# Two-layer transformer with mixed attention, convolution, gating and seven-product feed-forward

A Trainium2 kernel in Tile, and a series of changes to it. Each change is traced through the code, then its result is given.

The kernel keeps the residual stream feature-major, as eight blocks of 128 features by 768 tokens, and runs a mixer phase and a feed-forward phase per layer. The operands that `fm` takes are split into a high and a low part, and `fm` issues three matmuls per 128-row step and column range into PSUM, while ScalarE, VectorE and GpSimd evacuate, normalise and combine. Most feed-forward blocks use a seven-product scheme on token and feature halves, fed by weight units that `layer_feeds` lists in the order in which they are consumed. A clock in Python, `self.now`, advances in `fm`, and generators in `self.fast` issue their next instructions when their time is due, which fixes the written order of interleaved work. Buffers come from tagged pools with a fixed number of slots, and the framework derives the semaphores from the tile accesses.

## The kernel

This version passes the check below. Parts that the changes do not touch are left out, as marked.

~~~python
import math
from contextlib import ExitStack, contextmanager
import numpy as np
import concourse.bass as bass
import concourse.tile as tile
from concourse import mybir
F32 = mybir.dt.float32
F32R = mybir.dt.float32r
I32 = mybir.dt.int32
AF = mybir.ActivationFunctionType
ALU = mybir.AluOpType
AX = mybir.AxisListType
DEPTH = 2
EPS = 1e-6
BIG = 1e30
NS, NP = 512, 256
NT = NS + NP
SEQS = ((0, 4), (4, 2))
GATE_ORDER = (2, 1, 3, 0)
NFF = 22
FF_PLAIN = 2
HALF = NT // 2
FF_SEQ = (("u", 0), ("u", 1), ("u", 2), ("u", 3), ("d", 0, 2), ("u", 4), ("u", 5), ("u", 6), ("d", 2, 4), ("u", 7),
          ("u", 8), ("u", 9), ("u", 10), ("d", 6, 4), ("u", 11), ("u", 12), ("u", 13), ("u", 14), ("d", 10, 4),
          ("u", 15), ("u", 16), ("u", 17), ("u", 18), ("u", 19), ("d", 14, 2), ("u", 20), ("u", 21), ("d", 16, 2),
          ("d", 18, 4))
MC = {}
FC = {}
HC = {}
def _table(dst, items):
    o = 0
    for name, n in items:
        dst[name] = (o, n)
        o += n
    return o
N_MC = _table(MC, (("conv_w", 62), ("conv_b", 2), ("cln_g", 2), ("cln_b", 2), ("sgu_b", 4), ("gcq", 2), ("gckv", 1), ("mrow", 64), ("drow", 32), ("mcol", 2), ("dcol", 2)))
N_FC = _table(FC, (("an", 8), ("fn", 8), ("fw", 132), ("fb", 44)))
N_HC = _table(HC, (("ident", 128), ("qs", 1), ("m0", 256), ("m2s", 128), ("m1p", 128), ("m2p", 128),
                   ("dc0", 48), ("ds0", 48), ("dc1", 48), ("ds1", 48), ("mc", 96), ("ms", 96)))
N_HK = N_HC - 384
def fm_units(w):
    K, M = w.shape
    a = w.reshape(K // 512, 4, 128, M // 128, 128).transpose(3, 0, 2, 1, 4)
    return a.reshape(M // 128, K // 512, 128, 512)
def layer_units(i, l):
    w_in = i["w_in"][l]
    out = []
    def tok(w):
        for k in range(w.shape[0] // 128):
            out.append(w[128 * k:128 * k + 128])
    def pair(w):
        K, M = w.shape
        a = w.reshape(K // 256, 2, 128, M).transpose(0, 2, 1, 3).reshape(K // 256, 128, 2 * M)
        out.extend(a)
# ... lines 55 to 64 left out
    for b in GATE_ORDER:
        fg = fm_units(w_in[:, 3744 + 1024 * b:3744 + 1024 * b + 1024])
        fo = wo[b].reshape(2, 128, 4, 2, 128).transpose(2, 1, 3, 0, 4).reshape(4, 128, 512)
        for m in range(8):
            out.extend(fg[m])
            if m % 2 == 0:
                out.append(fo[m // 2])
    fw = fm_units(i["w_out"][l])
    for m in range(8):
# ... lines 74 to 88 left out
def rope_np(pos, dims, theta):
    inv = np.exp(np.float32(-math.log(theta)) * np.arange(0, dims, 2, dtype=np.float32) / np.float32(dims))
    ang = pos.astype(np.float32)[:, None] * inv.astype(np.float32)[None, :]
    return np.cos(ang).astype(np.float32), np.sin(ang).astype(np.float32)
def host_consts():
    c = np.zeros((128, N_HC), np.float32)
    def put(name, a):
        o, n = HC[name]
        c[:, o:o + n] = a.reshape(128, n)
# ... lines 98 to 118 left out
def layer_consts(i, l):
    c = np.zeros((128, N_MC), np.float32)
    f = np.zeros((128, N_FC), np.float32)
    def put(dst, tab, name, a):
        o, n = tab[name]
        dst[:, o:o + n] = np.broadcast_to(a, (128, n)) if a.ndim == 1 else a.reshape(128, n)
    def col(a):
        return a.reshape(-1, 128).T
    put(c, MC, "conv_w", i["conv_w"][l].T.reshape(2, 128, 31).transpose(1, 0, 2))
    put(c, MC, "conv_b", col(i["conv_b"][l]))
    put(c, MC, "cln_g", col(i["conv_ln_g"][l]))
    put(c, MC, "cln_b", col(i["conv_ln_b"][l]))
    put(c, MC, "sgu_b", i["sgu_b_s"][l].T)
    put(c, MC, "gcq", col(i["mla_g_cq"][l]))
    put(c, MC, "gckv", col(i["mla_g_ckv"][l]))
    mq, dq = [np.stack([i[n + "_qn"][l], i[n + "_kn"][l]]) for n in ("mla_g", "dil_g")]
    put(c, MC, "mrow", mq[:, 64:96].reshape(-1))
# ... lines 136 to 141 left out
    put(c, MC, "dcol", dcol.reshape(128, 2))
    put(f, FC, "an", col(i["attn_norm"][l]))
    put(f, FC, "fn", col(i["ffn_norm"][l]))
    put(f, FC, "fw", i["ffn_conv_w"][l].T.reshape(44, 128, 3).transpose(1, 0, 2))
    put(f, FC, "fb", col(i["ffn_conv_b"][l]))
    uq = i["mla_w_uq"][l].reshape(2, 128, 384).transpose(1, 0, 2).reshape(128, 768)
    ukv = i["mla_w_ukv"][l].reshape(128, 4, 2, 64).transpose(0, 2, 1, 3).reshape(128, 512)
    sln = np.broadcast_to(np.concatenate([i["sgu_ln_g"][l], i["sgu_ln_b"][l]]), (128, 512))
    ws = i["sgu_w_s"][l].transpose(2, 0, 1).reshape(128, 512)
    return c, f, np.concatenate([uq, ukv, sln, ws], axis=1)
class Feed:
    def __init__(self, out, a, b=None, name=None, eng=None, done=(), last=0):
        self.out, self.a, self.b, self.name, self.eng = out, a, b, name, eng
        self.done, self.last = done, last
def layer_feeds(l, widths):
    n = len(widths)
    n_ff = sum(4 if x[0] == "u" else 2 * x[2] for x in FF_SEQ)
    out, late = [], []
    pool, dve = (lambda nc: nc.gpsimd), (lambda nc: nc.vector)
    def plain(u):
        return Feed("raw", u, done=(u,), last=u)
    u = l * n
    out += [plain(u + i) for i in range(n - n_ff)]
    u += n - n_ff
    for step in FF_SEQ:
        if step[0] == "d" or step[1] < FF_PLAIN:
            c = 2 * step[2] if step[0] == "d" else 4
            new = [plain(u + i) for i in range(c)]
            out += new[:1] + late + new[1:]
            late = []
            u += c
            continue
        a11, a12, a21, a22 = range(u, u + 4)
        s1, s2, s4 = (f"s{x}_{u}" for x in (1, 2, 4))
        out += [
            Feed("raw", a11, last=a11),
            Feed("sum", a21, a22, s1, pool, last=a22),
        ] + late + [
            Feed("sum", s1, a11, s2, dve, done=(s1,), last=a22),
            Feed("raw", a12, last=a12),
            Feed("sum", s2, a12, s4, pool, done=(s2, s4, a12), last=a22),
            Feed("in", a21, a11, None, dve, done=(a21, a11), last=a22),
        ]
        late = [plain(a22)]
        u += 4
    assert u == l * n + n and not late
    return out
class Units:
    def __init__(self, net, n, w):
        self.net, self.n, self.w, self.have = net, n, w, []
    def __len__(self):
        return self.n * (512 // self.w)
    def __getitem__(self, k):
        per = 512 // self.w
        while len(self.have) <= k // per:
            self.have.append(self.net.unit())
        hi, lo = self.have[k // per]
        o = self.w * (k % per)
        return hi[:, o:o + self.w], lo[:, o:o + self.w]
class Net:
    WB = 9
    RB = 9
    SB = 3
    NW = 25
    T_HI = 3.0
    T_SUM = 1.8
    T_LO = 0.7
    NB = 24
    def __init__(self, ctx, tc, depth, widths, xin, wu, mcd, fcd, mud, hcd, out):
# ... lines 211 to 213 left out
        def pool(name, **kw):
            return ctx.enter_context(tc.tile_pool(name=name, bufs=1, **kw))
# ... lines 216 to 219 left out
        self.n = 0
        self.now = 0.0
        self.fast, self.slow = [], []
        self.di = self.live = 0
        self.feeds = [f for l in range(depth) for f in layer_feeds(l, widths)]
# ... lines 225 to 228 left out
    def h(self, name):
        o, n = HC[name]
        return self.hc[:, o:o + n] if o < N_HK else self.rc[:, o - N_HK:o - N_HK + n]
    def m(self, name):
        o, n = MC[name]
        return self.mct[:, o:o + n]
    def f(self, name):
        o, n = FC[name]
        return self.fct[:, o:o + n]
    @contextmanager
    def phase(self, name, ns, nmm):
        with self.tc.tile_pool(name=name, bufs=1) as self.pm, \
                self.tc.tile_pool(name=name + "ps", bufs=1, space=bass.MemoryType.PSUM) as self.pps:
            self.ns, self.nmm = ns, nmm
            yield
    def nm(self, s):
        self.n += 1
        return f"{s}_{self.n}"
    def mm_ps(self):
        return self.pps.tile([128, 1024], F32, tag="mm", name=self.nm("mm"), bufs=self.nmm)
    def ps(self, shape=(128, 512)):
        return self.pps.tile(list(shape), F32, tag="ps", name=self.nm("ps"), bufs=8 - 2 * self.nmm)
    def st(self, n):
        return self.pc.tile([128, n], F32, tag=f"st{(n + 7) // 8}", name=self.nm("st"), bufs=8)
    def b(self, shape=(128, NT), dt=F32):
        return self.ph.tile(list(shape), dt, tag="b", name=self.nm("b"), bufs=self.NB)
    def s(self, n=512):
        return self.pm.tile([128, n], F32, tag="s", name=self.nm("s"), bufs=self.ns)
    def q(self, us):
        self.now += us
        self.pump()
        self.step(self.now)
    def step(self, t):
        for e in list(self.fast):
            while e[0] <= t:
# ... lines 264 to 268 left out
        if self.slow and self.slow[0][0] <= t:
# ... lines 270 to 272 left out
            except StopIteration:
                self.slow.pop(0)
                if self.slow:
                    self.slow[0][0] = self.now
    def go_fast(self, gen, delay=0.0):
        self.fast.append([self.now + delay, gen])
    def go(self, gen):
        e = [self.now, gen]
        self.slow.append(e)
        return e
    def drain_one(self):
        self.now = max(self.now, min(x[0] for x in self.fast))
        self.step(self.now)
    def drain(self, e=None):
        while (e in self.slow) if e is not None else (self.slow or self.fast):
            t = min([x[0] for x in self.fast] + [x[0] for x in self.slow[:1]])
            self.now = max(self.now, t)
            self.step(self.now)
# ... lines 291 to 304 left out
    def room(self, n, live=0):
        return 2 * (self.live + live) + len(self.raws) + len(self.sums) + n <= self.NW
    def w(self, n, name, dt=F32):
        return self.pw.tile([128, n], dt, tag="w", name=self.nm(name), bufs=self.NW)
# ... lines 309 to 317 left out
    def can_sum(self):
        if self.fs >= len(self.feeds):
            return False
        f = self.feeds[self.fs]
        return f.last < self.di and not (f.out == "sum" and (len(self.sums) >= self.SB or not self.room(1)))
    def t_due(self):
        return self.t_raw[self.feeds[self.fs].last] + self.T_HI
# ... lines 325 to 341 left out
    def put_hi(self):
        raw = self.src[self.fh]
        self.live += 1
        hi = self.w(raw.shape[1], "whi", F32R)
        self.nc.scalar.copy(hi, raw)
        self.hi[self.fh] = hi
        self.t_hi[self.fh] = self.now
        self.fh += 1
# ... lines 350 to 358 left out
    def unit(self):
# ... lines 360 to 368 left out
        return self.ready.pop(0)
    def units(self, n, w):
        return Units(self, n, w)
    def release(self):
        self.live -= 1
    def split(self, hi, lo, src, scale=1.0):
        nc = self.nc
        if isinstance(scale, float) and scale == 1.0:
            nc.scalar.copy(hi, src)
            nc.vector.tensor_sub(lo, src, hi.bitcast(F32))
        else:
            nc.scalar.activation(hi, src, AF.Identity, scale=scale)
            nc.vector.scalar_tensor_tensor(lo, src, scale, hi.bitcast(F32), op0=ALU.mult, op1=ALU.subtract)
    def fm(self, segs, wts, xs, rel=0, k0=0, more=False):
        nc = self.nc
        K = len(xs)
        us = 3 * sum(c1 - c0 for _, c0, c1 in segs) / 2400.0
        for k in range(K):
            wh, wl = wts[k0 + k]
            xh, xl = xs[k]
            for i, (w, x) in enumerate(((wh, xh), (wh, xl), (wl, xh))):
                for ap, c0, c1 in segs:
                    nc.tensor.matmul(ap, w, x[:, c0:c1], start=(k == 0 and i == 0 and not more),
                                     stop=(k == K - 1 and i == 2), skip_group_check=more)
            if rel and k % rel == rel - 1:
                self.release()
            self.q(us)
    def halves(self, p):
        return ((p[:, 0:HALF], 0, HALF), (p[:, 512:512 + HALF], HALF, NT))
    def full(self, p):
        return ((p[:, 0:NS], 0, NS), (p[:, NS:NT], NS, NT))
    def tr(self, out, x):
        self.nc.tensor.transpose(out, x, self.ident)
    def tm(self, outs, wts, rel=0):
        nc = self.nc
        n = outs[0][0].shape[-1]
# ... lines 405 to 413 left out
    def rsqrt(self, ms, n):
        r = self.st(n)
        self.nc.gpsimd.tensor_tensor(r, ms, self.mhalf[:, 0:n], op=ALU.pow)
        return r
    def norm_begin(self):
        t = self.pc.tile([128, NT], F32, tag="ssq", name=self.nm("ssq"))
        self.ssq = t
        self.rbc = t
        self.rt = {0: self.pc.tile([128, 8], F32, tag="rt0", name=self.nm("rt0"), bufs=2),
                   NS: self.pc.tile([128, 4], F32, tag="rt1", name=self.nm("rt1"), bufs=2)}
        self.xg = {0: [], NS: []}
        self.hs = [(self.ph.tile([128, NT], F32R, tag="hh", name=self.nm("hh"), bufs=8),
                    self.ph.tile([128, NT], F32R, tag="hl", name=self.nm("hl"), bufs=8)) for _ in range(8)]
# ... lines 427 to 440 left out
    def x_in(self, k, x, g, c0, c1):
        e = [self.now, self.x_gen(k, x, g, c0, c1)]
        self.xg[c0].append(e)
        e[0] += next(e[1])
        self.fast.append(e)
# ... lines 446 to 455 left out
    def sq_in(self, k, x, c0, c1):
        e = [self.now, self.sq_gen(k, x, c0, c1)]
        self.xg[c0].append(e)
        e[0] += next(e[1])
        self.fast.append(e)
    def hnorm_gen(self, c0, g):
# ... lines 462 to 469 left out
        nc.vector.tensor_scalar(ms, stp[:, 0:n], 1.0 / 1024, EPS, op0=ALU.mult, op1=ALU.add)
        del stp
        r = self.rsqrt(ms, n)
        yield 3.0
# ... lines 474 to 477 left out
        bc = self.ps()
        nc.tensor.matmul(bc[:, 0:HALF], self.ones, dg, start=True, stop=True)
        del dg
        yield 0.7
        cols = slice(c0, c0 + HALF)
        nc.scalar.copy(self.rbc[:, cols], bc[:, 0:HALF])
        del bc
        yield 0.5
        late = None
        for k in range(8):
            h = self.xs[k][:, cols]
            nc.vector.scalar_tensor_tensor(h, h, g[:, k:k + 1], self.rbc[:, cols], op0=ALU.mult, op1=ALU.mult)
            late = self.split_late(late, self.hs[k][0][:, cols], self.hs[k][1][:, cols], h)
            yield 1.1
        self.split_late(late)
    def hnorm(self, c0, delay, g):
        e = [self.now + delay, None, 0]
        e[1] = self.hnorm_gen(c0, g)
        self.nrm[c0] = e
        self.fast.append(e)
    def split_late(self, late, hi=None, lo=None, src=None):
        if hi is not None:
            self.nc.scalar.copy(hi, src)
        if late is not None:
            self.nc.vector.tensor_sub(late[1], late[2], late[0].bitcast(F32))
        return hi, lo, src
    def t_gen(self):
        nc = self.nc
        a, b = slice(0, HALF), slice(HALF, NT)
        x1, x2 = self.xs[0:4], self.xs[4:8]
        t12, t4 = [None] * 4, [None] * 4
        self.tx = {"T1": [], "T2": [], "T3": [], "T4": []}
        late = None
        for k in range(4):
            nc.vector.tensor_sub(x1[k][:, a], x1[k][:, a], x1[k][:, b])
            t12[k] = self.b(dt=F32R), self.b(dt=F32R)
            late = self.split_late(late, t12[k][0][:, a], t12[k][1][:, a], x1[k][:, a])
            self.tx["T1"].append(tuple(t[:, a] for t in t12[k]))
            yield 1.1
        for k in range(4):
            nc.vector.tensor_sub(x1[k][:, b], x2[k][:, b], x1[k][:, b])
            nc.vector.scalar_tensor_tensor(x2[k][:, b], x2[k][:, b], -1.0, x1[k][:, a], op0=ALU.mult, op1=ALU.subtract)
            late = self.split_late(late, t12[k][0][:, b], t12[k][1][:, b], x2[k][:, b])
            self.tx["T2"].append(tuple(t[:, b] for t in t12[k]))
            yield 1.7
        for k in range(4):
            nc.vector.scalar_tensor_tensor(x2[k][:, a], x2[k][:, b], -1.0, x2[k][:, a], op0=ALU.mult, op1=ALU.subtract)
            if k % 2 == 0:
                t4 = self.b(dt=F32R), self.b(dt=F32R)
            c = (a, b)[k % 2]
            late = self.split_late(late, t4[0][:, c], t4[1][:, c], x2[k][:, a])
            self.tx["T4"].append(tuple(t[:, c] for t in t4))
            yield 1.1
        self.split_late(late)
    def t3_gen(self):
        late = None
        b = slice(HALF, NT)
        for k in range(4):
            late = self.split_late(late, self.hs[k][0][:, b], self.hs[k][1][:, b], self.xs[k][:, b])
            self.tx["T3"].append(tuple(t[:, b] for t in self.hs[k]))
            yield 0.8
        self.split_late(late)
        self.xs = None
    def run_out(self, e, n=None):
        if any(x is e for x in self.fast):
            for dt in e[1]:
                if n is not None and e[2] >= n:
                    e[0] = self.now + dt
                    return
            self.fast = [x for x in self.fast if x is not e]
    def x_done(self, c0):
        for e in self.xg[c0]:
            self.run_out(e)
        self.xg[c0] = []
    def norm_gen(self, c0, dil, after, e):
        nc = self.nc
        n = 4 if c0 == 0 else 2
        self.x_done(c0)
        cols = [slice(c0 + 128 * t, c0 + 128 * t + 128) for t in range(n)]
        if dil:
            cols += [slice(c0 + t, c0 + 128 * n, n) for t in range(n)]
        stp = self.ps()
        for i, c in enumerate(cols):
            nc.tensor.matmul(stp[:, i:i + 1], self.ssq[:, c], self.ones[:, 0:1], start=True, stop=True)
        w = len(cols)
        ms = self.st(w)
        nc.vector.tensor_scalar(ms, stp[:, 0:w], 1.0 / 1024, EPS, op0=ALU.mult, op1=ALU.add)
# ... lines 565 to 572 left out
        bc = self.ps()
        nc.tensor.matmul(bc[:, 0:128 * n], self.ones, dg, start=True, stop=True)
        yield 0.5
        nc.scalar.copy(self.rbc[:, c0:c0 + 128 * n], bc[:, 0:128 * n])
    def norm(self, c0, dil, delay, after=5.5):
        e = [self.now + delay, None, 0]
        e[1] = self.norm_gen(c0, dil, after, e)
        self.nrm[c0] = e
        self.fast.append(e)
    def finish(self, c0, n=None):
        e = self.nrm.get(c0)
        if e and not (n is not None and e[2] >= n):
            self.run_out(e, n)
    def r_of(self, g, t):
        r, n, i = (self.rt[0], 4, t) if t < 4 else (self.rt[NS], 2, t - 4)
        i += n * int(g > 0)
        return r[:, i:i + 1]
    def bin_tiles(self):
        return [(self.b(dt=F32R), self.b(dt=F32R)) for _ in range(2)]
    def to_bin(self, b, src, t, scale=1.0):
        nc = self.nc
        p = self.ps([128, 2, 128])
        for f in range(2):
            self.tr(p[:, f, :], src[:, 128 * f:128 * f + 128])
        for f in range(2):
            self.split(b[f][0][:, 128 * t:128 * t + 128], b[f][1][:, 128 * t:128 * t + 128], p[:, f, :], scale)
# ... lines 599 to 607 left out
    def rope(self, eng, r, tab, t, nt, n):
        nc = self.nc
        shp = [128, 2 * nt, 4, 2 * n]
        w = self.pm.tile(shp, F32, tag="rt", name=self.nm("rt"), bufs=1)
# ... lines 612 to 648 left out
    def mla_sums(self, t, c):
        nc = self.nc
        j = self.s(256)
        nc.scalar.activation(j, c[:, 0:256], AF.Square, accum_out=self.css[:, t:t + 1])
        nc.scalar.activation(j[:, 0:128], c[:, 256:384], AF.Square, accum_out=self.css[:, 6 + t:7 + t])
        nc.scalar.activation(j[:, 128:160], c[:, 384:416], AF.Square, accum_out=self.kr[:, t:t + 1])
        yield 0.0
# ... lines 656 to 744 left out
    def mla_job(self, t0, n, t, hh, qkT, v, b, sh):
        nc = self.nc
        S = 128 * n
        e = {}
        def score():
            e["sc"] = sc = self.ps()
            nc.tensor.matmul(sc[:, 0:S], qkT[hh][:, 128 * t:128 * t + 128], qkT[4 + hh][:, 128 * t0:128 * t0 + S],
                             start=True, stop=True)
        def low():
            e["mn"] = mn = self.st(1)
            nc.vector.tensor_reduce(mn, e["sc"][:, 0:S], axis=AX.X, op=ALU.min)
        def expo():
            e["P"] = P = self.s(S)
            if hh == 0:
                sh["l"] = self.st(4)
            nc.scalar.activation(P, e.pop("sc")[:, 0:S], AF.Exp, bias=e["mn"], scale=-1.0,
                                 accum_out=sh["l"][:, hh:hh + 1])
        def turn():
            P = e.pop("P")
            e["pt"] = pt = self.ps()
            for kb in range(n):
                self.tr(pt[:, 128 * kb:128 * kb + 128], P[:, 128 * kb:128 * kb + 128])
        def copy():
            e["PT"] = PT = self.s(S)
            pt = e.pop("pt")
            if hh % 2:
                nc.scalar.copy(PT, pt[:, 0:S])
            else:
                nc.vector.tensor_copy(PT, pt[:, 0:S])
        def value():
            if hh == 0:
                sh["po"] = self.ps((128, 4, 64))
            PT = e.pop("PT")
            for kb in range(n):
                nc.tensor.matmul(sh["po"][:, hh, :], PT[:, 128 * kb:128 * kb + 128],
                                 v[(t0 + kb) // 3][:, (t0 + kb) % 3, 64 * hh:64 * hh + 64], start=(kb == 0),
                                 stop=(kb == n - 1))
        def done():
            if hh == 3:
                r = self.st(4)
                nc.vector.reciprocal(r, sh["l"])
                mo = self.pm.tile([128, 256], F32, tag="mo", name=self.nm("mo"), bufs=2)
# ... lines 787 to 791 left out
    def late_bin(self, b, o, t, scale=1.0):
        self.to_bin(b, o, t, scale)
        yield 0.0
    def dcols(self, g, t):
        if g == 0:
            return slice(128 * t, 128 * t + 128)
        if t < 4:
            return slice(t, NS, 4)
        return slice(NS + t - 4, NT, 2)
# ... lines 801 to 838 left out
    def dil_sum(self, sq, dst):
        self.nc.vector.tensor_reduce(dst, sq.rearrange("p (h d) -> p h d", h=8), axis=AX.X, op=ALU.add)
        yield 0.0
# ... lines 842 to 893 left out
    def dil_job(self, g, si, t0, n, i0, nt, par, qT, kT, v, vs, sh):
        nc = self.nc
        if g == 0:
            lo, hi = max(0, 128 * i0 - 64), min(128 * n, 128 * i0 + 192)
            mk = self.h("m0")[:, lo - 128 * i0 + 64:hi - 128 * i0 + 64]
            W = hi - lo
# ... lines 900 to 902 left out
        else:
            mk = self.h("m0")[:, 64:192] if (g, si) == (1, 0) else self.h(f"m{g}" + "sp"[si])
            W = 128
# ... lines 906 to 908 left out
        def score():
            if par == 0:
                sh["ot"] = ot = self.pm.tile([128, nt, 264], F32, tag="ot", name=self.nm("ot"), bufs=3)
# ... lines 912 to 918 left out
        def low():
            e["P"] = P = self.s(nt * 2 * W).rearrange("p (a w) -> p a w", a=nt * 2)
            nc.vector.tensor_add(P, e.pop("sc")[:, :, :, 0:W].rearrange("p t h w -> p (t h) w"),
                                 mk.unsqueeze(1).broadcast_to([128, nt * 2, W]))
            nc.vector.tensor_reduce(sh["om"][:, :, :, par], P.rearrange("p (t h) w -> p t h w", t=nt), axis=AX.X,
                                    op=ALU.min)
        def expo():
            P = e["P"]
            for x in range(nt):
                for y in range(2):
                    nc.scalar.activation(P[:, 2 * x + y, :], P[:, 2 * x + y, :], AF.Exp,
                                         bias=sh["om"][:, x, y, par:par + 1], scale=-1.0,
                                         accum_out=sh["ol"][:, x, y, par:par + 1])
        def turn():
            P = e.pop("P")
# ... lines 934 to 938 left out
            else:
                for y in range(4):
                    self.tr(pt[:, y, :], P[:, y, :])
        def copy():
            pt = e.pop("pt")
            e["PT"] = PT = self.s().rearrange("p (a q) -> p a q", a=4)
            if W == 192:
                for z, (a, c, _) in enumerate(blocks):
                    nc.vector.tensor_copy(PT[0:c - a, 2 * z:2 * z + 2, :], pt[0:c - a, 2 * z:2 * z + 2, :])
            else:
                nc.vector.tensor_copy(PT, pt)
        def value():
            PT = e.pop("PT")
# ... lines 952 to 964 left out
        def done():
            if par == 1:
                ot = sh["ot"]
                nc.scalar.copy(ot[:, :, 0:256].rearrange("p t (h d) -> p t h d", d=64), sh["po"])
                self.go_fast(self.dil_store(g, [t for t, _ in ts], ot), 1.0)
                sh.clear()
        return score, low, expo, turn, copy, value, done
    def dil_store(self, g, ts, ot):
        for x, t in enumerate(ts):
            self.nc.sync.dma_start(out=self.do[g, self.dcols(g, t), :], in_=ot[:, x, :])
        yield 0.0
    def dil_merge(self):
# ... lines 977 to 979 left out
        def load(t):
            mg, stt = self.b((128, 3, 256)), self.st(24)
            src = self.do[:, 128 * t:128 * t + 128, :].rearrange("g p c -> p g c")
            nc.sync.dma_start(out=mg, in_=src[:, :, 0:256])
            nc.sync.dma_start(out=stt.rearrange("p (g c) -> p g c", g=3), in_=src[:, :, 256:264])
            return mg, stt.rearrange("p (g c) -> p g c", g=3)
        cur = load(0)
        yield 3.0
        for t in range(6):
# ... lines 989 to 1002 left out
            L = self.st(4)
# ... lines 1004 to 1032 left out
    def conv_glu(self, hc, t, pa):
        self.nc.vector.scalar_tensor_tensor(hc, t, 1.0, pa[:, 0:NT], op0=ALU.add, op1=ALU.mult)
        self.nc.gpsimd.tensor_mul(hc, hc, self.rbc)
    def conv_post(self, hc):
# ... lines 1037 to 1081 left out
        for t0, n in SEQS:
            S = 128 * n
# ... lines 1084 to 1097 left out
    def sgu(self):
# ... lines 1099 to 1103 left out
        for t in range(0, 6, 2):
# ... lines 1105 to 1107 left out
            U, V = self.b((128, 2, 256)), self.b((128, 2, 256))
# ... lines 1109 to 1136 left out
    def sgu_mix(self, t, U, V, b):
# ... lines 1138 to 1151 left out
        for x in range(2):
            self.to_bin(b, y[:, 256 * x:256 * x + 256], t + x, 0.5)
            yield 0.5
    def gating(self, bi, first, last):
        nc = self.nc
        b = self.bins[bi]
        for m in range(8):
# ... lines 1159 to 1170 left out
            if first:
                self.acc.append(t)
                continue
            a = self.acc[m]
            nc.gpsimd.tensor_add(a, a, t)
            if last:
                hi, lo = self.b(dt=F32R), self.b(dt=F32R)
                self.mg.append((hi, lo))
                self.go_fast(self.late_split(hi, lo, a), 2.0)
                self.acc[m] = None
        self.bins[bi] = None
    def late_split(self, hi, lo, a):
        nc = self.nc
        nc.scalar.activation(hi, a, AF.Identity, scale=0.5)
        yield 1.2
        nc.vector.scalar_tensor_tensor(lo, a, 0.5, hi.bitcast(F32), op0=ALU.mult, op1=ALU.subtract)
        yield 0.0
    def x_update(self, ps, x, m, g, c0, c1):
        self.nc.vector.tensor_add(x[:, c0:c1], x[:, c0:c1], ps)
        for a, b in ((0, NS), (NS, NT)):
            if c0 <= a and b <= c1:
                self.x_in(m, x, g, a, b)
    LAG = 4
    def add_x(self, p, x, m):
        self.nc.vector.tensor_add(x.rearrange("p (a c) -> p a c", a=2), x.rearrange("p (a c) -> p a c", a=2),
                                  p.rearrange("p (a c) -> p a c", a=2)[:, :, 0:HALF])
    def save_x(self, m, x, c0, c1):
        self.nc.sync.dma_start(out=self.xsp[m, :, c0:c1], in_=x[:, c0:c1])
        yield 0.0
    def proj_out(self):
        nc = self.nc
        self.xs = []
        self.norm_begin()
        self.xg = {0: [], HALF: []}
        src = self.xin if self.l == 0 else self.xsp
        for m in range(8):
            x = self.b()
            nc.sync.dma_start(out=x, in_=src[m])
            self.xs.append(x)
        for m in range(8 - self.LAG):
            p = self.mm_ps()
            self.fm(self.halves(p), self.units(2, 128), self.mg, rel=4)
            self.add_x(p, self.xs[m], m)
            self.sq_in(m, self.xs[m], 0, HALF)
            self.sq_in(m, self.xs[m], HALF, NT)
            self.go_fast(self.save_x(m, self.xs[m], 0, NT), 2.0)
        jobs = [(m, self.units(2, 128)) for m in range(8 - self.LAG, 8)]
        for c0 in (0, HALF):
            for i, (m, us) in enumerate(jobs):
                if i % 2 == 0:
                    p = self.mm_ps()
                pp = p[:, 512 * (i % 2):512 * (i % 2) + HALF]
                self.fm(((pp, c0, c0 + HALF),), us, self.mg, 4 if c0 else 0)
                x = self.xs[m][:, c0:c0 + HALF]
                nc.vector.tensor_add(x, x, pp)
                self.sq_in(m, self.xs[m], c0, c0 + HALF)
                self.go_fast(self.save_x(m, self.xs[m], c0, c0 + HALF), 1.5)
            self.hnorm(c0, 3.0, self.f("fn"))
    def lagged(self, jobs, g, fin):
        self.drain()
        for c0, c1 in ((0, NS), (NS, NT)):
            for i, (m, us, xs, x, rel) in enumerate(jobs):
                if i % 2 == 0:
                    pp = self.mm_ps()
                p = pp[:, 512 * (i % 2):512 * (i % 2) + 512]
                self.fm(((p[:, 0:c1 - c0], c0, c1),), us, xs, rel if c0 else 0)
                self.x_update(p[:, 0:c1 - c0], x, m, g, c0, c1)
                fin(m, x, c0, c1)
            self.norm(c0, True, 4.5)
    def ffn_conv(self, u, z, col, c0, c1):
        nc = self.nc
        w = self.f("fw")
        n = c1 - c0
        nc.vector.scalar_tensor_tensor(u[:, c0 + 1:c1], z[:, 0:n - 1], w[:, 3 * col:3 * col + 1], u[:, c0 + 1:c1],
                                       op0=ALU.mult, op1=ALU.add)
        nc.vector.scalar_tensor_tensor(u[:, c0:c1 - 1], z[:, 1:n], w[:, 3 * col + 2:3 * col + 3], u[:, c0:c1 - 1],
                                       op0=ALU.mult, op1=ALU.add)
    def ffn_mid(self, u, z, col):
        self.nc.scalar.activation(u, z, AF.Identity, scale=self.f("fw")[:, 3 * col + 1:3 * col + 2],
                                  bias=self.f("fb")[:, col:col + 1])
    def ffn_u(self, u, z, col):
        self.ffn_mid(u, z, col)
        yield 1.3
        for c0, c1 in ((0, NS), (NS, NT)):
            self.ffn_conv(u, z[:, c0:c1], col, c0, c1)
    def plain_half(self, z, c0, w, rel=0):
        p = self.ps()
        self.fm(((p[:, 0:HALF], c0, c0 + HALF),), w, self.hs, rel)
        self.nc.scalar.copy(z[:, c0:c0 + HALF], p[:, 0:HALF])
    def ffn_plain(self):
        cols = [c + j for j in range(FF_PLAIN) for c in (0, NFF)]
        n = 3
        wts = [self.units(2, 128) for _ in cols]
        zs = [self.b() for _ in cols]
        self.finish(0)
        for w, z in zip(wts[:n], zs):
            self.plain_half(z, 0, w)
        self.finish(HALF)
        e = [self.now, self.t_gen()]
        self.fast.append(e)
        for w, z in zip(wts[:n], zs):
            self.plain_half(z, HALF, w, 4)
        for w, z in zip(wts[n:], zs[n:]):
            self.plain_half(z, HALF, w)
            if w is wts[-1]:
                self.run_out(e)
                e = [self.now, self.t3_gen()]
                self.fast.append(e)
            self.plain_half(z, 0, w, 4)
        self.run_out(e)
        for j in range(FF_PLAIN):
            self.go_fast(self.ffn_block(j, *zs[2 * j:2 * j + 2]), 1.0 + 9.0 * j)
    def ffn_block(self, j, z1, z2):
        u = []
        for z, col in ((z1, j), (z2, NFF + j)):
            u.append(self.s(NT))
            yield from self.ffn_u(u[-1], z, col)
            yield 2.5
        yield from self.ffn_glu(*u, z2, *self.ffn_g(j))
    def ffn_g(self, j):
        self.gs[j] = self.b(dt=F32R), self.b(dt=F32R)
        return self.gs[j]
    def ffn_seven(self, j):
        nc = self.nc
        a, b = slice(0, HALF), slice(HALF, NT)
        one = lambda x: [tuple(t[:, x] for t in h) for h in self.hs]
        b11, b21, b22 = one(a)[0:4], one(a)[4:8], one(b)[4:8]
        z1, z2 = self.s(NT), self.s(NT)
        def prod(p, xs, more=False):
            self.fm(((p[:, 0:HALF], 0, HALF),), self.units(1, 128), xs, 4, more=more)
        X = self.ps()
        prod(X, b11)
        nc.scalar.copy(z1[:, a], X[:, 0:HALF])
        Z = self.ps()
        prod(Z, self.tx["T1"])
        nc.scalar.activation(z2[:, b], Z[:, 0:HALF], AF.Identity, scale=-1.0)
        self.ffn_rest()
        prod(X, self.tx["T2"], True)
        nc.scalar.copy(z1[:, b], X[:, 0:HALF])
        Y = self.ps()
        prod(Y, b21)
        nc.vector.tensor_add(z1[:, a], z1[:, a], Y[:, 0:HALF])
        del Y
        prod(Z, b22, True)
        nc.vector.tensor_add(z1[:, b], z1[:, b], Z[:, 0:HALF])
        del Z
        prod(X, self.tx["T3"], True)
        nc.vector.tensor_sub(z2[:, b], z2[:, b], X[:, 0:HALF])
        u1 = self.s(NT)
        self.go_fast(self.ffn_u(u1, z1, j), 0.5)
        self.rest = (j, X, z2, u1)
    def ffn_rest(self):
        if self.rest is None:
            return
        j, X, z2, u1 = self.rest
        self.rest = None
        self.fm(((X[:, 0:HALF], 0, HALF),), self.units(1, 128), self.tx["T4"], 4, more=True)
        self.nc.scalar.activation(z2[:, 0:HALF], X[:, 0:HALF], AF.Identity, scale=-1.0)
        self.go_fast(self.ffn_last(j, u1, z2), 0.5)
    def ffn_last(self, j, u1, z2):
        u2 = self.s(NT)
        yield from self.ffn_u(u2, z2, NFF + j)
        yield 2.0
        yield from self.ffn_glu(u1, u2, z2, *self.ffn_g(j))
    def ffn_glu(self, a, b, t, hi, lo):
        nc = self.nc
        nc.scalar.activation(t, a, AF.Tanh, scale=0.5)
        yield 1.2
        nc.vector.scalar_tensor_tensor(t, t, 1.0, a, op0=ALU.add, op1=ALU.mult)
        nc.gpsimd.tensor_mul(t, t, b)
        yield 3.0
        nc.scalar.activation(hi, t, AF.Identity, scale=0.5)
        yield 1.2
        nc.vector.scalar_tensor_tensor(lo, t, 0.5, hi.bitcast(F32), op0=ALU.mult, op1=ALU.subtract)
        yield 0.0
    def ffn(self):
# ... lines 1347 to 1350 left out
        def add(m, y):
            nc.gpsimd.dma_start(out=self.xsp[m], in_=y, accum_op=ALU.add)
            yield 0.0
        self.ffn_plain()
        for step in FF_SEQ[FF_PLAIN:]:
            j0 = step[1]
            if step[0] == "u":
                self.ffn_seven(j0)
                continue
            n = step[2]
            while any(j not in gs for j in range(j0, j0 + n)):
                self.drain_one()
            xs = [gs.pop(j) for j in range(j0, j0 + n)]
            if step != FF_SEQ[-1]:
                for m in range(8):
                    p = self.mm_ps()
                    o = n * (m % (4 // n))
                    if o == 0:
                        us = self.units(1, 128)
                    self.fm(self.full(p), us, xs, n * int(o + n == 4), o)
                    y = self.pm.tile([128, NT], F32, tag="y", name=self.nm("y"), bufs=3)
                    nc.scalar.copy(y, p[:, 0:NT])
                    self.go_fast(add(m, y), 1.0)
                    if o + n == 4:
                        self.ffn_rest()
                continue
            self.ffn_rest()
            self.drain()
            self.tx = None
            xx = []
            for m in range(8):
                x = self.b()
                nc.sync.dma_start(out=x, in_=self.xsp[m])
                xx.append(x)
            if last_l:
                self.drain()
                for m in range(8):
                    p = self.mm_ps()
                    self.fm(self.full(p), self.units(1, 128), xs, 4)
                    nc.vector.tensor_add(xx[m], xx[m], p[:, 0:NT])
                    nc.sync.dma_start(out=self.out[m], in_=xx[m])
                continue
            jobs = [(m, self.units(1, 128), xs, xx[m], 4) for m in range(8)]
            self.norm_begin()
            self.lagged(jobs, self.nan, lambda m, x, c0, c1: nc.sync.dma_start(out=self.xsp[m, :, c0:c1], in_=x[:, c0:c1]))
    def load_fc(self, l):
        fct = self.pc.tile([128, N_FC], F32, tag="fc", name=self.nm("fc"), bufs=2)
        self.nc.sync.dma_start(out=fct, in_=self.fcd[l])
        return fct
    def run(self):
        nc, tc = self.nc, self.tc
        self.xsp = self.pd.tile([8, 128, NT], F32, tag="xsp", name="xsp", bufs=1)
        self.hc = self.pc.tile([128, N_HK], F32, tag="hc", name="hc")
        self.ident = self.h("ident")
        self.ones = self.pc.tile([128, 128], F32, tag="ones", name="ones")
        self.mhalf = self.pc.tile([128, 16], F32, tag="mhalf", name="mhalf")
        nc.vector.memset(self.ones, 1.0)
        nc.vector.memset(self.mhalf, -0.5)
        with self.phase("first", 4, 2):
            self.fct = self.load_fc(0)
            self.norm_begin()
            xs = [self.b() for _ in range(8)]
            ds = [(xs[k][:, c0:c1], self.xin[k, :, c0:c1]) for c0, c1 in ((0, NS), (NS, NT)) for k in range(8)]
            ds.insert(8, (self.hc[:, 0:128], self.hcd[:, 0:128]))
            ds = iter(ds)
            def load():
                d = next(ds, None)
                if d:
                    nc.sync.dma_start(out=d[0], in_=d[1])
            load()
            for k in range(5):
                self.load_raw(k + 1)
                load()
            load()
            for c0, c1 in ((0, NS), (NS, NT)):
                for k in range(8):
                    if c0 == 0:
# ... lines 1428 to 1432 left out
                        load()
                    self.x_in(k, xs[k], self.f("an"), c0, c1)
                    self.x_done(c0)
                self.norm(c0, True, 30.0, 11.0)
            nc.sync.dma_start(out=self.hc[:, 128:N_HK], in_=self.hcd[:, 128:N_HK])
        for l in range(self.depth):
            self.l = l
            nfct = self.load_fc(l + 1) if l + 1 < self.depth else None
            with self.phase(f"mix{l}", 7, 2):
                self.mixer()
                self.proj_out()
                self.mg = None
            with self.phase(f"ffn{l}", 6, 2):
                if nfct is not None:
                    o, n = FC["an"]
                    self.nan = nfct[:, o:o + n]
                self.ffn()
            self.fct = nfct
    def mixer(self):
        nc, pm = self.nc, self.pm
        self.mct = pm.tile([128, N_MC], F32, tag="mc", name=self.nm("mc"))
        nc.sync.dma_start(out=self.mct, in_=self.mcd[self.l])
        self.do = self.pd.tile([3, NT, 264], F32, tag="do", name=self.nm("do"), bufs=2)
        self.rc = self.b((128, 384))
        nc.sync.dma_start(out=self.rc, in_=self.hcd[:, N_HK:N_HC])
        self.dtab = pm.tile([128, 2, 2, 6, 2, 16], F32, tag="dtab", name=self.nm("dtab"))
        self.bins = [None] * 4
        self.acc, self.mg = [], []
        self.mla_proj()
        ec = self.go(self.mla())
        self.go_fast(self.dil_tables(), 14.0)
        hc = self.conv_proj()
        ed = ec
        for g in range(3):
            t = self.dil_proj(g)
            self.drain(ed)
            ed = self.go(self.dil_attn(g, *t))
        em = self.go(self.dil_merge())
        ea = self.go(self.conv_post(hc))
        del hc, t
        self.sgu()
        assert GATE_ORDER == (2, 1, 3, 0)
        self.gating(2, True, False)
        self.gating(1, False, False)
        self.drain(em)
        self.gating(3, False, False)
        self.drain(ea)
        self.gating(0, False, True)
        self.drain()
def build(tc, depth, widths, xin, wu, mcd, fcd, mud, hcd, out):
    with ExitStack() as ctx:
        net = Net(ctx, tc, depth, widths, xin, wu, mcd, fcd, mud, hcd, out)
        with tc.manual_schedule():
            net.run()
def pack(inputs, depth=DEPTH):
# ... lines 1488 to 1492 left out
    for l in range(depth):
        for n, u in enumerate(us[l]):
            wu[l, n, :, :u.shape[1]] = u
    cs = [layer_consts(i, l) for l in range(depth)]
# ... lines 1497 to 1504 left out
def kernel(**inputs):
# ... lines 1506 to 1509 left out
    args = [nc.dram_tensor(n, a.shape, F32, kind="ExternalInput").ap() for n, a in arrays.items()]
    out = nc.dram_tensor("out", (8, 128, NT), F32, kind="ExternalOutput").ap()
# ... lines 1512 to 1517 left out
~~~

## The check

Each version is built for the chip and then run in the instruction-level simulator with its race detector on. The run must end, and the outputs must be finite and agree with the reference within bounds. A version can fail by a data race (a PSUM bank conflict among them), a semaphore race, a deadlock, NaN or inf, wrong values, a read of memory that it has not written, or a refusal by the build. The simulator fills memory that was never written with NaN and refuses most reads of bytes that still belong to an earlier tile. Tile gives a tile its slot at its first write; tiles of one tag take their slots in the order in which the code first writes them, while other ready work may be reordered; a deadlock over slots is found when the kernel is built.

## Change 1, to the kernel above

~~~diff
--- before.py
+++ after.py
@@ -1385,10 +1385,18 @@
             if last_l:
                 self.drain()
                 for m in range(8):
-                    p = self.mm_ps()
-                    self.fm(self.full(p), self.units(1, 128), xs, 4)
-                    nc.vector.tensor_add(xx[m], xx[m], p[:, 0:NT])
-                    nc.sync.dma_start(out=self.out[m], in_=xx[m])
+                    w = self.units(1, 128)
+                    if m < 6:
+                        p = self.mm_ps()
+                        self.fm(self.full(p), w, xs, 4)
+                        nc.vector.tensor_add(xx[m], xx[m], p[:, 0:NT])
+                        nc.sync.dma_start(out=self.out[m], in_=xx[m])
+                        continue
+                    for c0, c1 in ((0, NS), (NS, NT)):
+                        p = self.ps()
+                        self.fm(((p[:, 0:c1 - c0], c0, c1),), w, xs, 4 * int(c0 > 0))
+                        nc.vector.tensor_add(xx[m][:, c0:c1], xx[m][:, c0:c1], p[:, 0:c1 - c0])
+                        nc.sync.dma_start(out=self.out[m, :, c0:c1], in_=xx[m][:, c0:c1])
                 continue
             jobs = [(m, self.units(1, 128), xs, xx[m], 4) for m in range(8)]
             self.norm_begin()
~~~

In the last layer, the final two of the eight output blocks are computed and stored as separate NS and NP column ranges in `self.ps()` tiles instead of one `self.mm_ps()` tile each. Two things are to be checked: whether each block's weight unit `w` stays live through its second pass and is released exactly once, and whether the `ps` tag has a slot for each range.

`self.units(1, 128)` fetches its unit when `fm` first indexes it and keeps it in `have`. `xs` holds four pairs, so k runs from 0 to 3 and `k // per`, with `per` 4, is always 0. Both passes over a block therefore read the same pair. The first pass has `rel` 0 and calls no `release`; the second has `rel` 4, and only k = 3 meets `k % rel == rel - 1`. Each block fetches one unit and releases it once, after its last matmul.

The phase is opened with `nmm` 2, so tag `ps` has 8 - 2 * 2 = 4 slots of one 2 KiB bank. The two blocks make four tiles, of which 512 or 256 fp32 columns are used, and 512 exactly fills a bank. `self.ffn_rest()` and `self.drain()` stand earlier, so no pending product or generator still needs a `ps` tile. Every range starts its own group in its own bank, its `tensor_add` follows its `fm` directly, and the stores cover disjoint columns of `self.out[m]`.

Verdict: it passes the check.

Result: the version passed the check.

## Change 2, to the kernel above

~~~diff
--- before.py
+++ after.py
@@ -1276,14 +1276,17 @@
                 self.run_out(e)
                 e = [self.now, self.t3_gen()]
                 self.fast.append(e)
+                self.go_fast(self.ffn_block(0, *zs[0:2]), 1.0)
             self.plain_half(z, 0, w, 4)
         self.run_out(e)
-        for j in range(FF_PLAIN):
-            self.go_fast(self.ffn_block(j, *zs[2 * j:2 * j + 2]), 1.0 + 9.0 * j)
+        for j in range(1, FF_PLAIN):
+            self.go_fast(self.ffn_block(j, *zs[2 * j:2 * j + 2]), 12.0 * j)
+    def y(self):
+        return self.pm.tile([128, NT], F32, tag="y", name=self.nm("y"), bufs=3)
     def ffn_block(self, j, z1, z2):
         u = []
         for z, col in ((z1, j), (z2, NFF + j)):
-            u.append(self.s(NT))
+            u.append(self.y())
             yield from self.ffn_u(u[-1], z, col)
             yield 2.5
         yield from self.ffn_glu(*u, z2, *self.ffn_g(j))
~~~

The change queues `ffn_block(0, ...)` before the last plain half, delays block 1 to 12.0, and takes the blocks' `u` tiles from tag `y` instead of `s`. Two things are to be checked: whether block 0 frees its `y` tiles ahead of any block 1 write that needs one of the three slots, and whether tag `b` has slots for `gs[0]` when it is written.

When block 0 is queued, call it time 0, `zs[0]` and `zs[1]` have both halves, because the first two loops cover three columns. Block 0 first writes its `y` tiles at 1.0 and 4.8 and last reads them at 9.8, in the `scalar_tensor_tensor` and `tensor_mul` of `ffn_glu`. The last plain half adds 8 * 0.48 = 3.84, so block 1, delayed 12.0, starts no sooner than 15.84, and it stands behind block 0 in `self.fast`. Its writes wait only for reads already issued. Counted from the end of `ffn_plain`, the down-step copies come after thirteen products of 1.92, 24.96 in all, while block 1's last reads are due at 12.0 + 8.8 = 20.8.

Tag `b` has 24 slots. `self.xs` takes 8, `t_gen` 8 + 4 = 12 and `zs` 4, which fills it. `gs[0]` takes its slots at the writes of `hi` and `lo`, from 12.8 on. By 3.84 `t3_gen`, which issues the last reads of `self.xs`, has finished. Those 8 slots return, and 16 + 2 = 18 fit.

Verdict: it passes the check.

Result: the version passed the check.

## Change 3, to the kernel above

~~~diff
--- before.py
+++ after.py
@@ -173,12 +173,10 @@
             continue
         a11, a12, a21, a22 = range(u, u + 4)
         s1, s2, s4 = (f"s{x}_{u}" for x in (1, 2, 4))
+        out += [Feed("raw", a11, last=a11), Feed("raw", a12, last=a12)] + late
         out += [
-            Feed("raw", a11, last=a11),
             Feed("sum", a21, a22, s1, pool, last=a22),
-        ] + late + [
             Feed("sum", s1, a11, s2, dve, done=(s1,), last=a22),
-            Feed("raw", a12, last=a12),
             Feed("sum", s2, a12, s4, pool, done=(s2, s4, a12), last=a22),
             Feed("in", a21, a11, None, dve, done=(a21, a11), last=a22),
         ]
@@ -521,6 +519,10 @@
             self.tx["T2"].append(tuple(t[:, b] for t in t12[k]))
             yield 1.7
         for k in range(4):
+            late = self.split_late(late, self.hs[k][0][:, b], self.hs[k][1][:, b], x1[k][:, b])
+            self.tx["T3"].append(tuple(t[:, b] for t in self.hs[k]))
+            yield 0.8
+        for k in range(4):
             nc.vector.scalar_tensor_tensor(x2[k][:, a], x2[k][:, b], -1.0, x2[k][:, a], op0=ALU.mult, op1=ALU.subtract)
             if k % 2 == 0:
                 t4 = self.b(dt=F32R), self.b(dt=F32R)
@@ -528,14 +530,6 @@
             late = self.split_late(late, t4[0][:, c], t4[1][:, c], x2[k][:, a])
             self.tx["T4"].append(tuple(t[:, c] for t in t4))
             yield 1.1
-        self.split_late(late)
-    def t3_gen(self):
-        late = None
-        b = slice(HALF, NT)
-        for k in range(4):
-            late = self.split_late(late, self.hs[k][0][:, b], self.hs[k][1][:, b], self.xs[k][:, b])
-            self.tx["T3"].append(tuple(t[:, b] for t in self.hs[k]))
-            yield 0.8
         self.split_late(late)
         self.xs = None
     def run_out(self, e, n=None):
@@ -1253,30 +1247,31 @@
         yield 1.3
         for c0, c1 in ((0, NS), (NS, NT)):
             self.ffn_conv(u, z[:, c0:c1], col, c0, c1)
-    def plain_half(self, z, c0, w, rel=0):
-        p = self.ps()
-        self.fm(((p[:, 0:HALF], c0, c0 + HALF),), w, self.hs, rel)
-        self.nc.scalar.copy(z[:, c0:c0 + HALF], p[:, 0:HALF])
+    def flat(self, p):
+        z = self.s(NT)
+        self.nc.scalar.copy(z.rearrange("p (a c) -> p a c", a=2), p.rearrange("p (a c) -> p a c", a=2)[:, :, 0:HALF])
+        return z
     def ffn_plain(self):
         cols = [c + j for j in range(FF_PLAIN) for c in (0, NFF)]
         n = 3
-        wts = [self.units(2, 128) for _ in cols]
-        zs = [self.b() for _ in cols]
-        self.finish(0)
-        for w, z in zip(wts[:n], zs):
-            self.plain_half(z, 0, w)
-        self.finish(HALF)
-        e = [self.now, self.t_gen()]
-        self.fast.append(e)
-        for w, z in zip(wts[:n], zs):
-            self.plain_half(z, HALF, w, 4)
-        for w, z in zip(wts[n:], zs[n:]):
-            self.plain_half(z, HALF, w)
-            if w is wts[-1]:
-                self.run_out(e)
-                e = [self.now, self.t3_gen()]
+        wts = [self.units(2, 128) for _ in cols[:n]]
+        ps = [self.mm_ps() for _ in cols[:n]]
+        zs = []
+        for c0 in (0, HALF):
+            o = 512 * int(c0 > 0)
+            self.finish(c0)
+            if c0:
+                e = [self.now, self.t_gen()]
                 self.fast.append(e)
-            self.plain_half(z, 0, w, 4)
+            for i, w in enumerate(wts):
+                self.fm(((ps[i][:, o:o + HALF], c0, c0 + HALF),), w, self.hs, 4 * int(c0 > 0))
+                if c0:
+                    zs.append(self.flat(ps[i]))
+                    ps[i] = None
+        for col in cols[n:]:
+            p = self.mm_ps()
+            self.fm(self.halves(p), self.units(2, 128), self.hs, 4)
+            zs.append(self.flat(p))
         self.run_out(e)
         for j in range(FF_PLAIN):
             self.go_fast(self.ffn_block(j, *zs[2 * j:2 * j + 2]), 1.0 + 9.0 * j)
@@ -1295,27 +1290,26 @@
         a, b = slice(0, HALF), slice(HALF, NT)
         one = lambda x: [tuple(t[:, x] for t in h) for h in self.hs]
         b11, b21, b22 = one(a)[0:4], one(a)[4:8], one(b)[4:8]
+        p = self.mm_ps()
+        X, Y = p[:, 0:HALF], p[:, 512:512 + HALF]
         z1, z2 = self.s(NT), self.s(NT)
-        def prod(p, xs, more=False):
-            self.fm(((p[:, 0:HALF], 0, HALF),), self.units(1, 128), xs, 4, more=more)
-        X = self.ps()
+        def prod(ap, xs, more=False):
+            self.fm(((ap, 0, HALF),), self.units(1, 128), xs, 4, more=more)
         prod(X, b11)
-        nc.scalar.copy(z1[:, a], X[:, 0:HALF])
-        Z = self.ps()
+        nc.scalar.copy(z1[:, a], X)
+        prod(Y, b21)
+        nc.vector.tensor_add(z1[:, a], z1[:, a], Y)
+        self.ffn_rest()
+        Z = self.mm_ps()[:, 0:HALF]
         prod(Z, self.tx["T1"])
-        nc.scalar.activation(z2[:, b], Z[:, 0:HALF], AF.Identity, scale=-1.0)
-        self.ffn_rest()
+        nc.scalar.activation(z2[:, b], Z, AF.Identity, scale=-1.0)
         prod(X, self.tx["T2"], True)
-        nc.scalar.copy(z1[:, b], X[:, 0:HALF])
-        Y = self.ps()
-        prod(Y, b21)
-        nc.vector.tensor_add(z1[:, a], z1[:, a], Y[:, 0:HALF])
-        del Y
+        nc.scalar.copy(z1[:, b], X)
         prod(Z, b22, True)
-        nc.vector.tensor_add(z1[:, b], z1[:, b], Z[:, 0:HALF])
+        nc.vector.tensor_add(z1[:, b], z1[:, b], Z)
         del Z
         prod(X, self.tx["T3"], True)
-        nc.vector.tensor_sub(z2[:, b], z2[:, b], X[:, 0:HALF])
+        nc.vector.tensor_sub(z2[:, b], z2[:, b], X)
         u1 = self.s(NT)
         self.go_fast(self.ffn_u(u1, z1, j), 0.5)
         self.rest = (j, X, z2, u1)
@@ -1324,8 +1318,8 @@
             return
         j, X, z2, u1 = self.rest
         self.rest = None
-        self.fm(((X[:, 0:HALF], 0, HALF),), self.units(1, 128), self.tx["T4"], 4, more=True)
-        self.nc.scalar.activation(z2[:, 0:HALF], X[:, 0:HALF], AF.Identity, scale=-1.0)
+        self.fm(((X, 0, HALF),), self.units(1, 128), self.tx["T4"], 4, more=True)
+        self.nc.scalar.activation(z2[:, 0:HALF], X, AF.Identity, scale=-1.0)
         self.go_fast(self.ffn_last(j, u1, z2), 0.5)
     def ffn_last(self, j, u1, z2):
         u2 = self.s(NT)
@@ -1375,7 +1369,6 @@
                         self.ffn_rest()
                 continue
             self.ffn_rest()
-            self.drain()
             self.tx = None
             xx = []
             for m in range(8):
@@ -1442,7 +1435,7 @@
                 self.mixer()
                 self.proj_out()
                 self.mg = None
-            with self.phase(f"ffn{l}", 6, 2):
+            with self.phase(f"ffn{l}", 6, 3):
                 if nfct is not None:
                     o, n = FC["an"]
                     self.nan = nfct[:, o:o + n]
~~~

The change rebuilds the plain and seven-product steps on three `mm` tiles, reorders the feeds, folds `t3_gen` into `t_gen`, and removes a `self.drain()`. Two things are to be checked: whether every plain product reads the second half of `self.hs` before `t_gen` overwrites it with T3, and whether every `add(m, y)` into `self.xsp` is issued before the `xx` load of that block.

`t_gen` is queued ahead of three second-half products, 3 * 8 * 0.48 = 11.52 on the clock. Its yields reach T3 after 4 * 1.1 + 4 * 1.7 = 11.2, and `self.run_out(e)` stands after the fourth column, so that column's second half would read T3 in `self.hs`. In `("d", 16, 2)`, `add(7, y)` is due 1.0 ahead and nothing moves the clock before the `xx` loads. Both spoil values, but the build settles slots first.

Count tag `s`, six slots, from the end of `ffn_plain`. `flat` left four tiles. Block 0's first `u` comes at 1.0 and `z1` after 1.92: six. `ffn_conv` at 2.3 frees `zs[0]`; the second `u` takes that slot at 4.8. At 5.76 `nc.scalar.activation(z2[:, b], Z, AF.Identity, scale=-1.0)` needs a seventh.

`zs[1]` and both `u` need the `Tanh` of 8.6, `zs[2]` and `zs[3]` block 1's `ffn_mid` calls of 10.0 and 13.8, `z1` the later `nc.scalar.copy(z1[:, b], X)`. All are ScalarE instructions behind that activation under `tc.manual_schedule()`, in a strict FIFO queue. The circle closes.

Verdict: it deadlocks.

Result: the version deadlocked.

~~~text
DeadlockException: Deadlock detected!
Tile s_1487_8245 (needed by I-8308, InstActivation from kernel.py::1305) is waiting for a slot of tag 's' of pool 'ffn0' (bufs=6); all of that tag's slots are held by s_1463_8103, s_1472_8155, s_1484_8241, s_1486_8244, s_1490_8260, s_1496_8298.
If the tiles on a line above must be live at the same time, raise bufs= for their tag or give some of them another tag.
  line 1505, in kernel: with tile.TileContext(nc) as tc:
~~~

## Change 4, on top of change 1

~~~diff
--- before.py
+++ after.py
@@ -18,9 +18,9 @@
 SEQS = ((0, 4), (4, 2))
 GATE_ORDER = (2, 1, 3, 0)
 NFF = 22
-FF_PLAIN = 2
+FF_PLAIN = 3
 HALF = NT // 2
-FF_SEQ = (("u", 0), ("u", 1), ("u", 2), ("u", 3), ("d", 0, 2), ("u", 4), ("u", 5), ("u", 6), ("d", 2, 4), ("u", 7),
+FF_SEQ = (("u", 0), ("u", 1), ("u", 2), ("u", 3), ("u", 4), ("d", 0, 2), ("u", 5), ("u", 6), ("d", 2, 4), ("u", 7),
           ("u", 8), ("u", 9), ("u", 10), ("d", 6, 4), ("u", 11), ("u", 12), ("u", 13), ("u", 14), ("d", 10, 4),
           ("u", 15), ("u", 16), ("u", 17), ("u", 18), ("u", 19), ("d", 14, 2), ("u", 20), ("u", 21), ("d", 16, 2),
           ("d", 18, 4))
@@ -1217,9 +1217,7 @@
         jobs = [(m, self.units(2, 128)) for m in range(8 - self.LAG, 8)]
         for c0 in (0, HALF):
             for i, (m, us) in enumerate(jobs):
-                if i % 2 == 0:
-                    p = self.mm_ps()
-                pp = p[:, 512 * (i % 2):512 * (i % 2) + HALF]
+                pp = self.ps()[:, 0:HALF]
                 self.fm(((pp, c0, c0 + HALF),), us, self.mg, 4 if c0 else 0)
                 x = self.xs[m][:, c0:c0 + HALF]
                 nc.vector.tensor_add(x, x, pp)
@@ -1230,9 +1228,7 @@
         self.drain()
         for c0, c1 in ((0, NS), (NS, NT)):
             for i, (m, us, xs, x, rel) in enumerate(jobs):
-                if i % 2 == 0:
-                    pp = self.mm_ps()
-                p = pp[:, 512 * (i % 2):512 * (i % 2) + 512]
+                p = self.ps()
                 self.fm(((p[:, 0:c1 - c0], c0, c1),), us, xs, rel if c0 else 0)
                 self.x_update(p[:, 0:c1 - c0], x, m, g, c0, c1)
                 fin(m, x, c0, c1)
@@ -1261,7 +1257,7 @@
         cols = [c + j for j in range(FF_PLAIN) for c in (0, NFF)]
         n = 3
         wts = [self.units(2, 128) for _ in cols]
-        zs = [self.b() for _ in cols]
+        zs = [self.b() for _ in cols[:4]] + [self.y() for _ in cols[4:]]
         self.finish(0)
         for w, z in zip(wts[:n], zs):
             self.plain_half(z, 0, w)
@@ -1280,6 +1276,8 @@
         self.run_out(e)
         for j in range(FF_PLAIN):
             self.go_fast(self.ffn_block(j, *zs[2 * j:2 * j + 2]), 1.0 + 9.0 * j)
+    def y(self):
+        return self.pm.tile([128, NT], F32, tag="y", name=self.nm("y"), bufs=3)
     def ffn_block(self, j, z1, z2):
         u = []
         for z, col in ((z1, j), (z2, NFF + j)):
~~~

The change makes a third feed-forward block plain, reorders `FF_SEQ`, puts that block's `zs` in tag `y`, and gives `proj_out` and `lagged` products single `ps` tiles. Two things are to be checked: whether the three `y` slots serve both `zs[4:]` and the down-step copies without a circular wait, and whether the six `s` slots serve three plain blocks and the following `ffn_seven` calls.

`zs[4]` and `zs[5]` belong to block 2, which starts 19.0 after `ffn_plain`. By the yields it last reads `zs[4]` at 20.3 and `zs[5]` at 32.0. `("d", 0, 2)` follows thirteen products of 1.92, so its first copy into a `y` tile comes at 24.96 + 1.92 = 26.88, with only `zs[5]` still to be read. Each copy's `add` is due 1.0 later and the next copy is 1.92 or more later. The other two slots thus turn over on instructions already issued.

Blocks start at 1.0, 10.0 and 19.0 and last read their two `u` tiles 8.8 later, so one block at a time holds `s` slots. At 17.78 `ffn_last(3)` writes `u2` beside block 1's two, its own `z2` and `u1`, and the next call's `z1` and `z2`: a seventh tile. It waits for a slot that block 1's `scalar_tensor_tensor` and `tensor_mul` of 18.8 free, on VectorE and GpSimd. Their `Tanh`, due at 17.6, precedes `u2`'s `ffn_mid` on ScalarE, and `u2`'s `ffn_conv` is due only at 19.08, from a generator behind block 1's in `self.fast`. The wait ends; block 2 then makes six at 19.0 and five at 22.8, and `u1` of `ffn_seven(4)` makes six again at 25.46. In `proj_out` and `lagged` the add right after each `fm` is the last reader of its `ps` tile, so those four slots turn over too.

Verdict: it passes the check.

Result: the version passed the check.

## Change 5, on top of change 4

~~~diff
--- before.py
+++ after.py
@@ -18,9 +18,9 @@
 SEQS = ((0, 4), (4, 2))
 GATE_ORDER = (2, 1, 3, 0)
 NFF = 22
-FF_PLAIN = 3
+FF_PLAIN = 2
 HALF = NT // 2
-FF_SEQ = (("u", 0), ("u", 1), ("u", 2), ("u", 3), ("u", 4), ("d", 0, 2), ("u", 5), ("u", 6), ("d", 2, 4), ("u", 7),
+FF_SEQ = (("u", 0), ("u", 1), ("u", 2), ("u", 3), ("d", 0, 2), ("u", 4), ("u", 5), ("u", 6), ("d", 2, 4), ("u", 7),
           ("u", 8), ("u", 9), ("u", 10), ("d", 6, 4), ("u", 11), ("u", 12), ("u", 13), ("u", 14), ("d", 10, 4),
           ("u", 15), ("u", 16), ("u", 17), ("u", 18), ("u", 19), ("d", 14, 2), ("u", 20), ("u", 21), ("d", 16, 2),
           ("d", 18, 4))
@@ -1366,11 +1366,10 @@
                     if o == 0:
                         us = self.units(1, 128)
                     self.fm(self.full(p), us, xs, n * int(o + n == 4), o)
-                    y = self.pm.tile([128, NT], F32, tag="y", name=self.nm("y"), bufs=3)
+                    y = self.b() if step == FF_SEQ[-2] and m else self.y()
                     nc.scalar.copy(y, p[:, 0:NT])
                     self.go_fast(add(m, y), 1.0)
-                    if o + n == 4:
-                        self.ffn_rest()
+                    self.ffn_rest()
                 continue
             self.ffn_rest()
             self.drain()
~~~

The change returns to two plain blocks, calls `ffn_rest` after every down-step output block, and takes most `y` tiles of the `FF_SEQ[-2]` step from tag `b`. Two things are to be checked: whether the earlier `ffn_rest` takes its unit in the order `layer_feeds` emits, and whether the 24 `b` slots hold those tiles beside the live `tx`, `xs` and `gs` tiles.

For a down step `layer_feeds` emits `new[:1] + late + new[1:]`: its first unit, the pending `a22`, then the others. With n = 2 one unit serves m = 0 and m = 1; it is fetched at m = 0, stays in `us`, and is released where `o + n == 4`. `ffn_rest` now fetches after m = 0 instead of after m = 1. In both positions this is the second fetch, since the next down unit is fetched at m = 2. With n = 4 the call already followed m = 0. Later calls find `self.rest` None and return.

In `("d", 16, 2)` m = 0 uses `self.y()` and m = 1 to 7 take seven tiles of tag `b`. The eight T1 and T2 tiles were last read in `ffn_seven(21)`, the four T4 tiles in the `ffn_rest` after m = 0, and T3 lies in `self.hs`. Those reads are issued before the copy of m = 1, so 12 slots return. `xs` holds 4 and `gs[18]` to `gs[21]` hold 8; with seven copies that is 19 of 24. At the `xx` loads it is 8 + 7 + 8 = 23.

Verdict: it passes the check.

Result: the version passed the check.

## Change 6, to the kernel above

~~~diff
--- before.py
+++ after.py
@@ -173,12 +173,10 @@
             continue
         a11, a12, a21, a22 = range(u, u + 4)
         s1, s2, s4 = (f"s{x}_{u}" for x in (1, 2, 4))
+        out += [Feed("raw", a11, last=a11), Feed("raw", a12, last=a12)] + late
         out += [
-            Feed("raw", a11, last=a11),
             Feed("sum", a21, a22, s1, pool, last=a22),
-        ] + late + [
             Feed("sum", s1, a11, s2, dve, done=(s1,), last=a22),
-            Feed("raw", a12, last=a12),
             Feed("sum", s2, a12, s4, pool, done=(s2, s4, a12), last=a22),
             Feed("in", a21, a11, None, dve, done=(a21, a11), last=a22),
         ]
@@ -1253,30 +1251,37 @@
         yield 1.3
         for c0, c1 in ((0, NS), (NS, NT)):
             self.ffn_conv(u, z[:, c0:c1], col, c0, c1)
-    def plain_half(self, z, c0, w, rel=0):
-        p = self.ps()
-        self.fm(((p[:, 0:HALF], c0, c0 + HALF),), w, self.hs, rel)
-        self.nc.scalar.copy(z[:, c0:c0 + HALF], p[:, 0:HALF])
+    def flat(self, p):
+        z = self.b()
+        self.nc.scalar.copy(z.rearrange("p (a c) -> p a c", a=2), p.rearrange("p (a c) -> p a c", a=2)[:, :, 0:HALF])
+        return z
     def ffn_plain(self):
         cols = [c + j for j in range(FF_PLAIN) for c in (0, NFF)]
         n = 3
-        wts = [self.units(2, 128) for _ in cols]
-        zs = [self.b() for _ in cols]
-        self.finish(0)
-        for w, z in zip(wts[:n], zs):
-            self.plain_half(z, 0, w)
-        self.finish(HALF)
-        e = [self.now, self.t_gen()]
-        self.fast.append(e)
-        for w, z in zip(wts[:n], zs):
-            self.plain_half(z, HALF, w, 4)
-        for w, z in zip(wts[n:], zs[n:]):
-            self.plain_half(z, HALF, w)
-            if w is wts[-1]:
+        wts = [self.units(2, 128) for _ in cols[:n]]
+        ps = [self.mm_ps() for _ in cols[:n]]
+        zs = []
+        for c0 in (0, HALF):
+            o = 512 * int(c0 > 0)
+            self.finish(c0)
+            if c0:
+                e = [self.now, self.t_gen()]
+                self.fast.append(e)
+            for i, w in enumerate(wts):
+                self.fm(((ps[i][:, o:o + HALF], c0, c0 + HALF),), w, self.hs, 4 * int(c0 > 0))
+                if c0:
+                    zs.append(self.flat(ps[i]))
+                    ps[i] = None
+        for col in cols[n:]:
+            p = self.mm_ps()
+            w = self.units(2, 128)
+            self.fm(((p[:, 512:512 + HALF], HALF, NT),), w, self.hs)
+            if col == cols[-1]:
                 self.run_out(e)
                 e = [self.now, self.t3_gen()]
                 self.fast.append(e)
-            self.plain_half(z, 0, w, 4)
+            self.fm(((p[:, 0:HALF], 0, HALF),), w, self.hs, 4)
+            zs.append(self.flat(p))
         self.run_out(e)
         for j in range(FF_PLAIN):
             self.go_fast(self.ffn_block(j, *zs[2 * j:2 * j + 2]), 1.0 + 9.0 * j)
@@ -1295,27 +1300,26 @@
         a, b = slice(0, HALF), slice(HALF, NT)
         one = lambda x: [tuple(t[:, x] for t in h) for h in self.hs]
         b11, b21, b22 = one(a)[0:4], one(a)[4:8], one(b)[4:8]
+        p = self.mm_ps()
+        X, Y = p[:, 0:HALF], p[:, 512:512 + HALF]
         z1, z2 = self.s(NT), self.s(NT)
-        def prod(p, xs, more=False):
-            self.fm(((p[:, 0:HALF], 0, HALF),), self.units(1, 128), xs, 4, more=more)
-        X = self.ps()
+        def prod(ap, xs, more=False):
+            self.fm(((ap, 0, HALF),), self.units(1, 128), xs, 4, more=more)
         prod(X, b11)
-        nc.scalar.copy(z1[:, a], X[:, 0:HALF])
-        Z = self.ps()
+        nc.scalar.copy(z1[:, a], X)
+        prod(Y, b21)
+        nc.vector.tensor_add(z1[:, a], z1[:, a], Y)
+        self.ffn_rest()
+        Z = self.mm_ps()[:, 0:HALF]
         prod(Z, self.tx["T1"])
-        nc.scalar.activation(z2[:, b], Z[:, 0:HALF], AF.Identity, scale=-1.0)
-        self.ffn_rest()
+        nc.scalar.activation(z2[:, b], Z, AF.Identity, scale=-1.0)
         prod(X, self.tx["T2"], True)
-        nc.scalar.copy(z1[:, b], X[:, 0:HALF])
-        Y = self.ps()
-        prod(Y, b21)
-        nc.vector.tensor_add(z1[:, a], z1[:, a], Y[:, 0:HALF])
-        del Y
+        nc.scalar.copy(z1[:, b], X)
         prod(Z, b22, True)
-        nc.vector.tensor_add(z1[:, b], z1[:, b], Z[:, 0:HALF])
+        nc.vector.tensor_add(z1[:, b], z1[:, b], Z)
         del Z
         prod(X, self.tx["T3"], True)
-        nc.vector.tensor_sub(z2[:, b], z2[:, b], X[:, 0:HALF])
+        nc.vector.tensor_sub(z2[:, b], z2[:, b], X)
         u1 = self.s(NT)
         self.go_fast(self.ffn_u(u1, z1, j), 0.5)
         self.rest = (j, X, z2, u1)
@@ -1324,8 +1328,8 @@
             return
         j, X, z2, u1 = self.rest
         self.rest = None
-        self.fm(((X[:, 0:HALF], 0, HALF),), self.units(1, 128), self.tx["T4"], 4, more=True)
-        self.nc.scalar.activation(z2[:, 0:HALF], X[:, 0:HALF], AF.Identity, scale=-1.0)
+        self.fm(((X, 0, HALF),), self.units(1, 128), self.tx["T4"], 4, more=True)
+        self.nc.scalar.activation(z2[:, 0:HALF], X, AF.Identity, scale=-1.0)
         self.go_fast(self.ffn_last(j, u1, z2), 0.5)
     def ffn_last(self, j, u1, z2):
         u2 = self.s(NT)
@@ -1375,7 +1379,6 @@
                         self.ffn_rest()
                 continue
             self.ffn_rest()
-            self.drain()
             self.tx = None
             xx = []
             for m in range(8):
@@ -1442,7 +1445,7 @@
                 self.mixer()
                 self.proj_out()
                 self.mg = None
-            with self.phase(f"ffn{l}", 6, 2):
+            with self.phase(f"ffn{l}", 6, 3):
                 if nfct is not None:
                     o, n = FC["an"]
                     self.nan = nfct[:, o:o + n]
~~~

The change moves plain and seven-product steps onto three `mm` tiles, reorders the feeds to match, keeps `t3_gen`, and removes the `self.drain()` before the `xx` loads. Two things are to be checked: whether the three `mm` slots cover `X`, `Z` and the down-step tiles while `self.rest` is pending, and whether every `add(m, y)` into `self.xsp` is issued before its block is loaded.

`nmm` 3 gives tag `mm` three slots of two banks. A pending `self.rest` keeps one tile for its `X`. The next `ffn_seven` takes a second for `X` and `Y`, and calls `ffn_rest`, the last reader of the first, before `Z` is written. `X` and `Y` lie in different banks, so starting `Y` clears no written-bits of `X`. In a down step the pending `X` leaves two slots for `p`. Three slots suffice.

`add(m, y)` is due 1.0 after it is queued. In `("d", 16, 2)` each m adds 2 * 0.96 = 1.92, which issues `add(0)` to `add(6)`. After m = 7 `ffn_rest` finds `self.rest` None, emptied at m = 1. `gs[21]` appeared 0.5 + 1.3 + 2.0 = 3.8 after that, inside the remaining 11.52, so `drain_one` is not called. Nothing moves the clock, and `self.xsp[7]` is loaded while `add(7, y)` still waits in `self.fast`.

`xx[7]` therefore lacks hidden blocks 16 and 17. In layer 0 the late add is overwritten by `fin`, and layer 1 spreads the loss over all features of both sequences before losing its own.

Verdict: it gives wrong values.

Result: the version gave wrong values.

~~~text
output 0 (1, 256, 1024): relative error 1.126e-01 (under 2e-2 is asked for); farthest at (0, 177, 461): -10.155351638793945 for 0.27552303671836853
output 1 (1, 512, 1024): relative error 9.757e-02 (under 2e-2 is asked for); farthest at (0, 3, 456): 0.8705295324325562 for -8.239184379577637
~~~
